# A change to a kernel

A Trainium2 kernel in raw Bass. Each change is traced through the code before it is run; then its result is given, and at the end why.

## The inputs

From the reference program:

~~~python
D_MODEL = 1024
BATCH = 1
SEQ = 512
DEPTH = 2
N_MIXERS = 2
HEAD_DIM_A = 64
DIL_GROUPS = ((128, 1), (512, 4), (2048, 16))
HEADS_PER_GROUP_A = 6
N_HEADS_A = HEADS_PER_GROUP_A * len(DIL_GROUPS)
WIDTH_A = N_HEADS_A * HEAD_DIM_A
N_BUCKETS = 32
T5_MAX_DISTANCE = 1024
N_HEADS_B = 16
QK_NOPE_DIM = 64
QK_ROPE_DIM = 32
V_HEAD_DIM = 64
Q_LORA_RANK = 256
KV_LORA_RANK = 128
WIDTH_B = N_HEADS_B * V_HEAD_DIM
IN_B = Q_LORA_RANK + KV_LORA_RANK + QK_ROPE_DIM + WIDTH_B
ROPE_THETA = 10000.0
Q_BLOCK = 128
DEPTH_A = (DEPTH + N_MIXERS - 1) // N_MIXERS
DEPTH_B = DEPTH // N_MIXERS
DEEPNORM_ALPHA = (2.0 * DEPTH) ** 0.25
DEEPNORM_BETA = (8.0 * DEPTH) ** -0.25
LN_EPS = 1e-5
RMS_EPS = 1e-6
NEG_INF = -1e30
N_META = 16
D_RNN = D_MODEL
LRU_HEADS = 16
LRU_HEAD_DIM = D_RNN // LRU_HEADS
CONV_A = 4
LRU_C = 8.0
D_CONV = D_MODEL
CONV_B = 3
N_GROUPS = 4
EXPERTS_PER_GROUP = 8
N_EXPERTS = N_GROUPS * EXPERTS_PER_GROUP
TOP_K = 2
D_EXPERT = D_MODEL // 2
BLK = 128
def setup_inputs(seed=0):
    out = dict(first_inputs(seed))
    for name, value in second_inputs(seed + 1).items():
        if name != "x":
            out[name + "_2"] = value
    return out
def setup_inputs(seed=0):
    import zlib
    import numpy as np
    out = dict(_drawn_inputs(seed))
    spreads = {}
    factors = {'c': 2.848,
     'rel_bias': 8.0,
     'ada_b': 8.0,
     'a_w_in': 4.845,
     'a_w_out': 6.33,
     'b_w_in': 2.958,
     'b_q_norm': 8.0,
     'b_w_uq': 8.0,
     'b_kv_norm': 8.0,
     'b_w_out': 2.967,
     'lru_conv_b_2': 3.353,
     'lru_b_a_2': 41.419,
     'lru_b_i_2': 21.352,
     'moe_b_group_2': 5.532,
     'moe_b_expert_2': 17.858}
    for name, (base, spread) in spreads.items():
        noise = np.random.default_rng([zlib.crc32(name.encode()), seed]).standard_normal(out[name].shape)
        drawn = base * np.exp(spread * noise) if base else spread * noise
        out[name] = __import__('jax').numpy.asarray(drawn.astype(out[name].dtype))
    for name, factor in factors.items():
        out[name] = (out[name] * factor).astype(out[name].dtype)
    return out
~~~

## The kernel

This version passes the check below. Parts that the changes do not touch are left out, as marked.

~~~python
from collections import deque
from contextlib import ExitStack
import numpy as np
import concourse.bass as bass
from concourse import mybir
F32 = mybir.dt.float32
BF16 = mybir.dt.bfloat16
I32 = mybir.dt.int32
U32 = mybir.dt.uint32
ALU = mybir.AluOpType
ACT = mybir.ActivationFunctionType
AX = mybir.AxisListType
P = 128
D = 1024
DC = D // P
S = 512
NT = S // P
META = 16
TM = META + S
# ... lines 20 to 34 left out
NE = 32
# ... lines 36 to 40 left out
HEAVY = 7
FIXED = 2
NBS = NE + HEAVY
# ... lines 44 to 65 left out
        step = dil // 4 if g == 2 else 1
# ... lines 67 to 89 left out
def plan_slabs():
# ... lines 91 to 103 left out
    out += [("sc_in", 0, (t, h)) for h in range(2) for t in (1, 2, 0)] + [("sc_out", 0, s) for s in range(2)]
    out += expert_stream(1)
    return out
STREAM = plan_slabs()
TURN = {k: n for n, k in enumerate(STREAM)}
def place_slabs():
    slot, use, prev, last, ring_at = [], [], [], {}, 0
    for n, (kind, l, at_) in enumerate(STREAM):
        if kind == "expert":
            if n == TURN[("expert", l, (0, 0))]:
# ... lines 114 to 133 left out
SC0 = P
LN0 = SC0 + 24
LNROWS = 80
# ... lines 137 to 144 left out
assert [c for _, c in BLOCKS] == [NBS - FIXED + i for i in range(FIXED)] + [c for g in range(HEAVY) for c in (
    2 * g, 2 * g + 1, *range(2 * HEAVY + 3 * g, 2 * HEAVY + 3 * g + 3))] + list(range(5 * HEAVY, NBS - FIXED))
LENT_BACK = sum(s <= LAST_LENT for s, _ in BLOCKS)
BLOCKS_TO = [sum(s <= t for s, _ in BLOCKS) for t in range(NE)]
assert len(BLOCKS) == NBS and sorted(c for _, c in BLOCKS) == list(range(NBS))
def routers_after(order, hold):
    after = [[order[i - 1]] if i else [] for i in range(len(order))]
# ... lines 152 to 154 left out
def with_router(out, l, order, hold=False):
    j = []
    for t, done_ in zip(order, routers_after(order, hold)):
        j += [f"{out}_{t}"] + [f"router{l}_{s}" for s in done_]
    return j + [f"router{l}_{order[-1]}", f"ranks{l}", f"order{l}", f"table{l}"]
ORDER_C = (0, 4, 1, 2, 3)
def plan_jobs():
# ... lines 162 to 172 left out
        j += [f"qr_{h}"] * (h % 4 == 0) + [f"kn_{h}", f"qn_{h}"]
    j += [f"outB_{t}" for t in range(NT)]
    for c in range(DC):
# ... lines 176 to 183 stand in the diff
for _i in range(10):
    FILL_A.setdefault(2 + 2 * _i, []).append(f"qkv1_{_i}")
    FILL_A.setdefault(26 + _i * 4 // 10, []).append(f"qkv2_{_i}")
for _i, (_l, _s) in enumerate(LATE_MODS):
    FILL_A.setdefault(MOD_AT[_i], []).append(f"mod{_l}_{_s}")
FILL_A[25] = ["gateb0"]
for _i in range(7):
# ... lines 191 to 196 stand in the diff
OUT = {n: i for i, n in enumerate(n for n in JOBS if n[:3] == "out")}
UNITS_A = [(0, 2 * c + i, n) for c in range(GC) for n in range(NT) for i in range(2)] + \
    [(g, h, None) for g in (1, 2) for h in range(HPG)]
# ... lines 200 to 205 left out
def build(nc, a, out):
    with ExitStack() as ctx:
        def sb(name, shape, dt=F32):
            return ctx.enter_context(nc.sbuf_tensor(name, shape, dt))
        def sem(name):
            return ctx.enter_context(nc.semaphore(name))
        ring = sb("ring", [P, RING * SLAB])
        arena = sb("arena", [P, 25600])
# ... lines 214 to 217 left out
        before = sb("before", [P, P], BF16)
        ones_h = sb("ones_h", [P, P], BF16)
        cols = sb("cols", [P, LN0 + LNROWS])
# ... lines 221 to 243 left out
        ps = ctx.enter_context(nc.psum_tensor("ps", [P, 8, 512], F32))
        def at(o, n):
            return arena[:, o:o + n]
        X = at(0, 5 * D).rearrange("p (t d) -> p t d", d=D)
        HT = at(6144, DC * TM).rearrange("p (c t) -> p c t", t=TM)
        R0 = 10368
        M0 = R0 + 1920
        qkv_at = [0, R0 + 4608]
        oT_a = at(R0, 9 * S).rearrange("p (c t) -> p c t", t=S)
# ... lines 253 to 257 left out
        q_g = [at(qkv_at[g % 2], GC * S).rearrange("p (c t) -> p c t", t=S) for g in range(GROUPS)]
        k_g = [at(qkv_at[g % 2] + 1536, GC * S).rearrange("p (c t) -> p c t", t=S) for g in range(GROUPS)]
        v_g = [at(qkv_at[g % 2] + 3072, NT * GW).rearrange("p (t f) -> p t f", f=GW) for g in range(GROUPS)]
        sg_a = at(qkv_at[1], 9 * S).rearrange("p (c t) -> p c t", t=S)
        rows_m = at(R0 + 9216, 3 * S).rearrange("p (g t) -> p g t", t=S)
        rows_d = at(R0 + 10752, 3 * S).rearrange("p (g t) -> p g t", t=S)
        rows_t = at(R0 + 12288, S)
        rows_s = at(R0 + 12800, S)
        vB = at(0, NT * D).rearrange("p (t f) -> p t f", f=D)
        sgB = at(R0, DC * S).rearrange("p (c t) -> p c t", t=S)
        qB = [at(R0 + 4096 + 512 * i, S) for i in range(4)]
        kB = [at(R0 + 8192 + 512 * i, S) for i in range(4)]
        q_swap = at(R0 + 10240, S)
        q_rope = at(R0 + 12288, S)
        fold4 = at(R0 + 8192, ROPE)
        kr_parts = at(R0 + 8704, S)
        krB = at(R0 + 6144, S)
        latB = at(R0 + 6656, 3 * S).rearrange("p (c t) -> p c t", t=S)
        rot = at(R0 + 11264, 2 * S).rearrange("p (c t) -> p c t", t=S)
        tmp_b = [at(R0 + 12288, S), at(R0 + 12800, S)]
        pt_b = [at(4096, 512), at(R0 + 14592, 512), at(4608, 512), at(R0 + 10752, 512)]
        oT_b = HT[:, :, META:TM]
        yT = at(R0, DC * TM).rearrange("p (c t) -> p c t", t=TM)
        sT = at(R0 + 4224, 2 * TM).rearrange("p (c t) -> p c t", t=TM)
        fold_meta = at(R0 + 7920, META)
# ... lines 283 to 288 left out
        tB = at(R0 + 13732, TM)
        xcs = [at(R0 + 8192 + TM * i, TM) for i in range(2)]
        NC_ = S + 2
# ... lines 292 to 297 stand in the diff
        hs = [at(M0 + 4608 + 256 * i, 256) for i in range(2)]
        hb = [at(M0 + 5120 + 256 * i, 256).rearrange("p (c h t) -> p h c t", c=2, h=2) for i in range(2)]
        yo = [at(M0 + 5632 + 512 * i, 512) for i in range(2)]
# ... lines 301 to 345 left out
        def dram(name, shape, dt=F32):
            return nc.dram_tensor(name, shape, dt, kind="Internal").ap()
        bvec = dram("bias_vectors", [HPG, 3, 512])
        x1_d = dram("x1_rows", [S, D])
        h_d = [dram(f"h_rows{l}", [(TM, S)[l], D]) for l in range(2)]
        ya_d = [dram(f"assignment_rows{l}", [2 * (TM, S)[l], D]) for l in range(2)]
# ... lines 352 to 364 left out
        vec_own, act_own = sem("vec_own"), sem("act_own")
# ... lines 366 to 368 left out
        turn_copied = [sem(f"turn_copied{h}") for h in range(2)]
# ... lines 370 to 373 left out
        factors_ready, yT_ready, silu_ready = sem("factors_ready"), sem("yT_ready"), sem("silu_ready")
# ... lines 375 to 390 left out
        gu_ready, tanh_ready, hs_ready, tg_ready, hb_ready, y_ready, yo_ready = (
            sem(n) for n in ("gu_ready", "tanh_ready", "hs_ready", "tg_ready", "hb_ready", "y_ready", "yo_ready"))
# ... lines 393 to 396 left out
        comb_done = sem("comb_done")
        gate_diags, summed_tile, bank_stats, row_scaled = (sem(n) for n in ("gate_diags", "summed_tile", "bank_stats", "row_scaled"))
        row_done = [sem(f"row_done{t}") for t in range(NT)]
# ... lines 400 to 405 stand in the diff
        def bank(name):
            return 2 * (JOB[name] % 2)
        def tokens(tile):
            return slice(0, META) if tile == 4 else slice(META + P * tile, META + P * (tile + 1))
        def rows_of(tile):
            return META if tile == 4 else P
        LN_TILES = [(l, t) for l, ts in ((0, range(4)), (1, range(4)), (2, ORDER_C), (3, (4, 0, 1, 2, 3)),
                                         (4, range(4)), (5, range(4))) for t in ts]
        LN = {k: i for i, k in enumerate(LN_TILES)}
# ... lines 415 to 418 left out
        COMBINED = {k: i for i, k in enumerate(k for k in LN_TILES if k[0] in (3, 5))}
        TURNED = {k: i for i, k in enumerate((k, t) for k in range(6) for t in (ORDER_C if k == 3 else ((4,) if 2 <= k <= 4 else ()) + (0, 1, 2, 3)))}
        def taken(eng, name):
            eng.wait_ge(proj_free[JOB[name] % 2], JOB[name] // 2 + 1)
        FIRST_TURNS = [(t, h) for pair in ((0, 1), (2, 3)) for h in range(2) for t in pair]
        def first_bank(t, h):
            return ps[:, 4 + 2 * (t % 2) + (h if t < 2 else 0), :]
        def ht_wait(eng, k):
            for h in range(2):
                eng.wait_ge(turn_copied[h], TURNED[(k, 3)] + 1)
        def turn_scales(k, t, c):
# ... lines 430 to 435 left out
            return cols[:, g:g + 1], cols[:, b:b + 1]
        def turned_whole(k, t):
            return k == 4 and t != 3
        def pair_rows(j):
            return P if 2 * j + 1 < NBS else CAP
        def turned_pair(n):
            return ps[:, 0:2, :].rearrange("p b (c t) -> p (b c) t", t=P)[:, :, 0:n]
        def turn_bank(n, h):
            return ps[:, 4 + 2 * (n % 2) + h, :]
        def done(eng, name):
            eng.wait_ge(proj_done, JOB[name] + 1)
# ... lines 447 to 465 left out
        block = ctx.enter_context(nc.Block())
        def consumed(turn):
            kind, l, s = STREAM[turn]
# ... lines 469 to 474 stand in the diff
                "wout_a": lambda: "outA_3",
                "win_b": lambda: ("lat_3", "sgB_3", "sgB_7")[s],
                "ukv": lambda: "kn_14", "uq": lambda: "qn_14",
# ... lines 478 to 484 stand in the diff
        def source(kind, l, s):
            def cols_(w, c0, n):
# ... lines 487 to 489 left out
            if kind == "ada":
                return cols_(a["ada_w"][l], 512 * s, 512)
            if kind == "win_a":
                return cols_(a["a_w_in"][0], WA * s[0] + GW * s[1], GW)
            if kind == "wout_a":
                return rows_(a["a_w_out"][0], 512 * s, min(512, WA - 512 * s))
            if kind == "win_b":
                lo = (0, 416, 928)[s]
                return cols_(a["b_w_in"][0], lo, (416, 512, 512)[s])
            if kind == "ukv":
                return rows_(a["b_w_ukv"][0], 0, KVL)
            if kind == "uq":
                return rows_(a["b_w_uq"][0], 0, QL)
            if kind == "wout_b":
                return rows_(a["b_w_out"][0], 512 * s, 512)
            if kind == "lru_in":
                return cols_(a["lru_w_in_2"][0], 512 * s, 512)
            if kind == "lru_out":
                return rows_(a["lru_w_out_2"][0], 512 * s, 512)
            if kind == "sc_in":
                return cols_(a["sc_w_in_2"][0], D * s[0] + 512 * s[1], 512)
# ... lines 511 to 517 left out
        def shaped(turn, c, n):
            return slab(turn)[:, 0:c * n].rearrange("p (c n) -> p c n", n=n)
        def expert_slab(turn, w):
            return shaped(turn, DC, FE) if w < 2 else shaped(turn, 2, 2 * D)
        def landed(eng, turn):
            eng.wait_ge(slab_landed[SLOT[turn]], 16 * USE[turn])
        def tail_at(t):
            return (0, 8, 16, 44)[t]
        def tail(t, i):
            c = tail_at(t) + i
# ... lines 528 to 533 stand in the diff
        def _(sp):
            def dense(turn):
                if PREV[turn] is not None:
                    sp.wait_ge(*consumed(PREV[turn]))
                src = source(*STREAM[turn])
                sp.dma_start(shaped(turn, src.shape[1], src.shape[2]), src).then_inc(slab_landed[SLOT[turn]], 16)
            def experts(l):
                chosen, first = {}, TURN[("expert", l, (0, 0))]
                for _, _, (at_, w) in expert_stream(l):
                    turn = TURN[("expert", l, (at_, w))]
# ... lines 544 to 546 left out
                        chosen[at_] = at_
                    elif w == 0:
                        chosen[at_] = sp.value_load(order_i[RANK[at_]:RANK[at_] + 1, 0:1], min_val=0, max_val=NE - 1)
# ... lines 550 to 556 stand in the diff
                        sp.wait_ge(h_out, 16 * (5 if l == 0 else 9))
                        sp.wait_ge(xe_landed[NPR * l % 2], 16 * (NPR * l // 2 + 1))
                    sp.dma_start(expert_slab(turn, w), expert_source(l, chosen[at_], w)).then_inc(slab_landed[SLOT[turn]], 16)
                if l == 0:
                    for turn in range(first + 3 * NE, first + 3 * NE + 2):
                        dense(turn)
                o, base = ov[l], first + RING - 1
                sp.wait_ge(y_ready, NBS * (l + 1))
# ... lines 565 to 585 left out
            e0, e1 = TURN[("expert", 0, (0, 0))], TURN[("expert", 1, (0, 0))]
# ... lines 587 to 604 left out
        def _(pe):
            count = [0]
            def begin(name, ahead=0):
# ... lines 608 to 611 left out
                return ps[:, 2 * (n % 2), :], ps[:, 2 * (n % 2) + 1, :]
# ... lines 613 to 615 left out
            def product(dst, pairs):
                for i, (w, m) in enumerate(pairs):
                    ins = pe.matmul(dst, w, m, start=i == 0, stop=i == len(pairs) - 1)
                return ins
            def turn_tile(k, t):
                n = TURNED[(k, t)]
                r = rows_of(t)
                for h in range(2):
                    if n >= 2:
                        pe.wait_ge(turn_copied[0], n - 1)
                        pe.wait_ge(turn_copied[1], n - 1)
# ... lines 627 to 656 left out
            def router(l):
                def tile(t):
                    n = TURNED[((3, 5)[l], t)]
                    for h in range(2):
                        pe.wait_ge(turn_copied[h], n + 1)
# ... lines 662 to 673 left out
            def start_early(jobs, k, t=2, lo=0, hi=SPLIT):
                for h in range(2):
                    pe.wait_ge(turn_copied[h], TURNED[(k, t)] + 1)
# ... lines 677 to 681 left out
            def feature_major(name, w, cols_, moving, m=P):
                lo = SPLIT if name in started else 0
                banks = started.pop(name) if name in started else begin(name)
                end(chunk(banks, w, cols_, moving, m, lo, TM))
            WHOLE = (META, TM)
# ... lines 687 to 693 left out
            def start_out(name, ahead, tile, y, parts, made=None):
                started[name] = begin(name, ahead)
                for k in range(len(parts) - 1):
                    if made:
                        pe.wait_ge(made, k + 1)
                    for h, b in enumerate(started[name]):
                        out_products(b, h, tile, y, parts, (k,))
# ... lines 701 to 877 left out
            turns = [TURN[("wout_a", 0, s)] for s in range(3)]
# ... lines 879 to 991 left out
            turns = [TURN[("wout_b", 0, s)] for s in range(2)]
# ... lines 993 to 1020 left out
            turns = [TURN[("lru_out", 0, s)] for s in range(2)]
# ... lines 1022 to 1031 left out
            def meta_out():
# ... lines 1033 to 1035 left out
                pe.matmul(b0[0:META, :], fold_meta, meta_parts[:, 0:512], start=True, stop=True).then_inc(half_out, 1)
                end(pe.matmul(b1[0:META, :], fold_meta, meta_parts[:, 512:D], start=True, stop=True))
            for k in range(DC - 1):
                pe.wait_ge(yT_ready, k + 1)
                meta_part(k)
            start_out("outC_0", 1, 0, lambda k: yT[:, k, tokens(0)], parts_c)
            pe.wait_ge(yT_ready, DC)
# ... lines 1043 to 1093 left out
            def block_in(l, n):
                B = NBS * l + n
                tg, tu = (TURN[("expert", l, (BLOCKS[n][0], w))] for w in range(2))
# ... lines 1097 to 1103 left out
                landed(pe, tg)
                wide(expert_slab(tg, 0), 0, rows_t, 2 + B % 2).then_inc(gate_done, 1)
                landed(pe, tu)
                wide(expert_slab(tu, 1), 1, rows_t, 2 + B % 2).then_inc(gu_ready, 1)
            def block_turn(l, n):
                B = NBS * l + n
# ... lines 1110 to 1113 left out
            def block_out(l, n):
                B = NBS * l + n
                td = TURN[("expert", l, (BLOCKS[n][0], 2))]
                landed(pe, td)
# ... lines 1118 to 1120 left out
                down(expert_slab(td, 2), hb[B % 2], 6 + B % 2).then_inc(y_ready, 1)
            def over_blocks(l):
                o, base = ov[l], TURN[("expert", l, (0, 0))] + RING - 1
# ... lines 1124 to 1143 left out
            def experts(l):
# ... lines 1145 to 1147 left out
                for n in range(NBS):
# ... lines 1149 to 1154 left out
                    if n % 2 and n + 3 < NBS:
                        turn_pair(l, (n + 3) // 2)
                block_out(l, NBS - 1)
                pe.wait_ge(yo_ready, NBS * (l + 1))
# ... lines 1159 to 1161 left out
            HALVES = ((META - 2, META - 2 + 257), (META - 2 + 257, TM))
            first = [(f"{n}_0", t, shaped(t, DC, 512), slice(0, P), HALVES)
                     for n, t in (("cg", TURN[("sc_in", 0, (1, 0))]), ("cv", TURN[("sc_in", 0, (2, 0))]))]
# ... lines 1165 to 1167 left out
            start_early(first, 4, 0, 0, META + P)
            turn_tile(4, 2)
            start_early(first, 4, 1, META + P, HALVES[1][0])
# ... lines 1171 to 1188 stand in the diff
            experts(1)
            pe.wait_ge(alpha_done, 9)
            for t in (1, 2):
                for h in range(2):
                    pe.matmul(ps[:, 2 * (t - 1) + h, :], ident[:], X[:, t, 512 * h:512 * h + 512], start=True, stop=False)
            pe.wait_ge(gate_diags, 4)
            for t in (1, 2):
                pe.wait_ge(yin_in[t], 32)
                for h in range(2):
                    for k in range(2):
                        ins = pe.matmul(ps[:, 2 * (t - 1) + h, :], gate_diag[:, t - 1, k, :], yin[t][:, k, 512 * h:512 * h + 512],
# ... lines 1200 to 1205 left out
        for u, (g, h, n) in enumerate(UNITS_A):
# ... lines 1207 to 1210 left out
        def halves(ap2):
            return ap2.rearrange("p (a b) -> p a b", a=2)
        def job_bank(name, n=512):
            return ps[:, bank(name), 0:n]
        def job_pair(name, n=512):
            return ps[:, bank(name):bank(name) + 2, 0:n]
        def col(name, i=0):
            return cols[:, PROWS[name] + i:PROWS[name] + i + 1]
# ... lines 1219 to 1223 left out
        def _(act):
            own = [0]
            def mark(ins):
                own[0] += 1
                ins.then_inc(act_own, 1)
            def settle():
                act.wait_ge(act_own, own[0])
            def free(ins, name):
                ins.then_inc(proj_free[JOB[name] % 2], 1)
            load_params(act, PARAMS)
            taken(act, "params")
            act.activation(csilu[:, 0, :], cols[:, PROWS["c"]:PROWS["c"] + DC], ACT.Tanh, scale=0.5).then_inc(lam_a, 1)
            act.wait_ge(lam_b, 1)
            mark(act.activation(lamc[:, 1, :], lamc[:, 0, :], ACT.Exp, scale=-1.0))
            settle()
# ... lines 1239 to 1246 left out
            def turn_copy(k, t):
                n = TURNED[(k, t)]
                r = rows_of(t)
                for h in range(2 if turned_whole(k, t) else 1):
                    act.wait_ge(turned, 2 * n + 1 + h)
                    src = turn_bank(n, h)
                    for c in range(4):
                        scale, bias = turn_scales(k, t, 4 * h + c)
                        ins = act.activation(HT[:, 4 * h + c, tokens(t)], src[:, r * c:r * (c + 1)], ACT.Identity, bias=bias, scale=scale)
                        if c < 3:
                            mark(ins)
                    ins.then_inc(turn_copied[h], 1)
            def normed_and_turned(k, l, order, lag=0):
                for i, t in enumerate(order):
# ... lines 1261 to 1299 left out
            def first_turn_copy(t, h):
                act.wait_ge(turned, FIRST_TURNS.index((t, h)) + 1)
                for c in range(4):
# ... lines 1303 to 1305 left out
                    if c == 2:
                        ins.then_inc(turn_copied[h], 1)
# ... lines 1308 to 1328 left out
            def silu_tanh(name, dst, n=512):
                done(act, name)
                act.activation(dst, job_bank(name, n), ACT.Tanh, scale=0.5).then_inc(silu_ready, 1)
            def pt_copy(U, pT):
# ... lines 1333 to 1336 left out
                act.activation(pT[U % 4][:, 0:w], ps[:, (6, 1)[U % 2], 0:w], ACT.Copy).then_inc(pt_copied, 1)
# ... lines 1338 to 1366 left out
            act.activation(at(R0 + 9216, 3 * S)[0:HPG, :], at(R0 + 9216, 3 * S)[0:HPG, :], ACT.Exp).then_inc(fac_exp, 1)
# ... lines 1368 to 1370 left out
            for c in range(3):
                done(act, f"lat_{c}")
                act.activation(sgB[:, c, :], job_bank(f"lat_{c}"), ACT.Square).then_inc(lat_sq, 1)
# ... lines 1374 to 1381 left out
            for i in range(4):
                act.activation(kB[i][NOPE:QW, :], krB[0:ROPE, :], ACT.Copy).then_inc(kr_ready, 1)
# ... lines 1384 to 1400 left out
            def rope_out(h):
                act.wait_ge(rotated, h // 4 + 1)
                r = ROPE * (h % 4)
                act.activation(qB[h % 4][NOPE:QW, :], q_rope[r:r + ROPE, :], ACT.Copy).then_inc(qr_ready, 1)
# ... lines 1405 to 1429 left out
            def lru_decay(c):
                if c >= 2:
                    act.wait_ge(yT_ready, c - 1)
# ... lines 1433 to 1442 left out
            for c in range(DC):
                done(act, f"uy_{c}")
                if c:
                    taken(act, f"uy_{c - 1}")
                act.activation(halves(tA), job_pair(f"uy_{c}", 264), ACT.Square).then_inc(gelu_sq, 1)
                act.wait_ge(gelu_in, c + 1)
                act.activation(tB, tB, ACT.Tanh, scale=GELU_C).then_inc(gelu_th, 1)
                done(act, f"ux_{c}")
                if c:
                    act.wait_ge(xc_ready, c)
                free(act.activation(halves(upad[:, 3:TM + 3]), job_pair(f"ux_{c}", 264), ACT.Copy), f"ux_{c}")
# ... lines 1454 to 1456 left out
            done(act, "metaC")
            free(act.activation(halves(meta_parts), job_pair("metaC"), ACT.Copy), "metaC")
            normed_and_turned(3, 2, ORDER_C, lag=1)
            def xet_copy(l, j):
                J, n = NPR * l + j, pair_rows(j)
                act.wait_ge(xt_done, J + 1)
                if J >= 2:
                    act.wait_ge(gu_ready, NBS * l + max(0, 2 * j - 2))
# ... lines 1465 to 1471 left out
            def gate_tanh(B):
# ... lines 1473 to 1475 left out
                act.activation(zg[B % 2], ps[:, 2 + B % 2, 0:256], ACT.Tanh, scale=0.5).then_inc(tanh_ready, 1)
            def yo_copy(B):
                act.wait_ge(y_ready, B + 1)
                if B >= 2:
                    act.wait_ge(yo_sent[B % 2], 16 * (B // 2))
                act.activation(yo[B % 2], ps[:, 6 + B % 2, :], ACT.Copy).then_inc(yo_ready, 1)
            def experts(l):
                xet_copy(l, 0)
                for B in range(NBS * l, NBS * (l + 1)):
                    gate_tanh(B)
                    if B == NBS * l:
                        xet_copy(l, 1)
                    if B > NBS * l:
                        yo_copy(B - 1)
                    n = B - NBS * l
                    if n % 2 and n + 3 < NBS:
                        xet_copy(l, (n + 3) // 2)
                yo_copy(NBS * (l + 1) - 1)
# ... lines 1494 to 1496 left out
                with act.If(n_over > 0):
                    for j in range(NOVER):
                        with act.If(n_over > j):
# ... lines 1500 to 1504 left out
                            act.activation(zg[0], ps[:, 2, 0:256], ACT.Tanh, scale=0.5).then_inc(o["t"], 1)
# ... lines 1506 to 1510 left out
                            act.activation(yo[0], ps[:, 6, :], ACT.Copy).then_inc(o["yo"], 1)
# ... lines 1512 to 1518 left out
                mark(act.activation(adr[:, 0:nt, 0:NG], adr[:, 0:nt, 0:NG], ACT.Exp))
                act.activation(sm[:, 5, 0:nt], sm[:, 4, 0:nt], ACT.Exp).then_inc(pg_exp, 1)
# ... lines 1521 to 1531 stand in the diff
            act.wait_ge(gate_diags, 4)
            mark(act.activation(tail(2, 3), eps_col, ACT.Sqrt))
            settle()
# ... lines 1535 to 1543 left out
        def _(vec):
            own = [0]
            def mark(ins):
                own[0] += 1
                ins.then_inc(vec_own, 1)
            def settle():
                vec.wait_ge(vec_own, own[0])
            def step(ins):
                mark(ins)
                settle()
            def free(ins, name):
                ins.then_inc(proj_free[JOB[name] % 2], 1)
            done(vec, "params")
            free(vec.tensor_copy(cols[:, 0:NROWS], job_bank("params", NROWS)), "params")
            taken(vec, "params")
            lam = cols[:, PROWS["lam"]:PROWS["lam"] + DC]
            vec.scalar_tensor_tensor(lamc[:, 0, :], lam, -1.0, lam, ALU.mult, ALU.max).then_inc(lam_b, 1)
            mark(vec.tensor_scalar(lamc[:, 3, :], lam, -1.0, 0.0, ALU.mult, ALU.max))
            for i, n in enumerate(("b_a", "b_i")):
                mark(vec.tensor_scalar(half_b[:, i, :], cols[:, PROWS[n]:PROWS[n] + DC], 0.5, None, ALU.mult))
            vec.wait_ge(lam_a, 1)
            step(vec.scalar_tensor_tensor(csilu[:, 0, :], csilu[:, 0, :], 1.0, cols[:, PROWS["c"]:PROWS["c"] + DC], ALU.add, ALU.mult))
# ... lines 1566 to 1570 left out
            def modulation_sum(l, s):
                turn = TURN[("ada", l, s)]
                w = shaped(turn, DC, 512)
                landed(vec, turn)
# ... lines 1575 to 1580 left out
            def modulation(l, s):
                name = f"mod{l}_{s}"
                done(vec, name)
                o = PROWS["ada_b"] + 24 * l + 4 * s
                free(vec.scalar_tensor_tensor(mod[:, l, 4 * s:4 * s + 4], job_bank(name, 4), 1.0 if s in (2, 3) else 0.0,
                                              cols[:, o:o + 4], ALU.add, ALU.add), name)
            def turn_copy(k, t):
                n = TURNED[(k, t)]
                r = rows_of(t)
                vec.wait_ge(turned, 2 * n + 2)
                if k == 4:
                    vec.wait_ge(turn_copied[1], n)
                src = turn_bank(n, 1)
                for c in range(4):
                    scale, bias = turn_scales(k, t, 4 + c)
                    ins = vec.tensor_scalar(HT[:, 4 + c, tokens(t)], src[:, r * c:r * (c + 1)], scale, bias, ALU.mult, ALU.add)
                    if c < 3:
                        mark(ins)
                ins.then_inc(turn_copied[1], 1)
            def finish_and_turn(k, order, finish, logits=None, choose=None, hold=False):
                after, pending = routers_after(order, hold), []
                for i, t in enumerate(order):
# ... lines 1603 to 1670 left out
            def mod_copy(i):
                vec.wait_ge(mod_row, i + 1)
                vec.tensor_copy(mod_rows[i], job_bank(f"mod0_{FIRST_MODS[i]}")).then_inc(mod_sum, 1)
# ... lines 1674 to 1680 left out
            def first_turn_copy(t, h):
                vec.wait_ge(turned, FIRST_TURNS.index((t, h)) + 1)
                for c in range(4):
# ... lines 1684 to 1686 left out
                    if c == 2:
                        ins.then_inc(turn_copied[h], 1)
# ... lines 1689 to 1789 left out
            vec.tensor_tensor(m_, spread(t_, 1, 3), m_, ALU.subtract).then_inc(fac_in, 1)
# ... lines 1791 to 1931 left out
            vec.tensor_reduce(fold_meta, ident[:].rearrange("p (g m) -> p m g", m=32)[:, 0:META, :], AX.X, ALU.add).then_inc(fold_meta_set, 1)
            settle()
            def lru_scan(c):
# ... lines 1935 to 1941 left out
                vec.scalar_tensor_tensor(yT[:, c, :], sT[:, c % 2, :], 0.25, yT[:, c, :], ALU.mult, ALU.mult).then_inc(yT_ready, 1)
            for c in range(DC):
# ... lines 1944 to 1947 left out
                vec.tensor_tensor(halves(tB), halves(tA), job_pair(name, 264), ALU.mult).then_inc(gelu_in, 1)
# ... lines 1949 to 1964 left out
            def route(l):
# ... lines 1966 to 1968 left out
                vec.tensor_tensor(sm[:, 4, 0:nt], e8[:, 0:nt, 1], e8[:, 0:nt, 0], ALU.subtract).then_inc(pg_in, 1)
# ... lines 1970 to 2030 left out
                vec.tensor_scalar(pair_tok[lo], slot_tok[lo, 0:NBS:2], 1, None, ALU.arith_shift_right).then_inc(tok_ready, 1)
                vec.tensor_scalar(pair_tok[hi, 0:NBS // 2], slot_tok[hi, 1:NBS:2], 1, None, ALU.arith_shift_right).then_inc(tok_ready, 1)
# ... lines 2033 to 2035 left out
                vec.tensor_scalar(slot_tok[lo, NBS:NBLK], slot_tok[lo, NBS:NBLK], 1, None, ALU.arith_shift_right).then_inc(tok_ready, 1)
# ... lines 2037 to 2043 left out
            def hidden(B):
                vec.wait_ge(tanh_ready, B + 1)
                z, b = zg[B % 2], 2 + B % 2
                vec.scalar_tensor_tensor(z, z, 1.0, ps[:, b, 0:256], ALU.add, ALU.mult).then_inc(zg_ready, 1)
# ... lines 2048 to 2050 left out
                vec.scalar_tensor_tensor(hs[B % 2], z, 0.5, ps[:, b, 256:512], ALU.mult, ALU.mult).then_inc(hs_ready, 1)
            def hidden_copy(B):
                if B >= 2:
                    vec.wait_ge(y_ready, B - 1)
                vec.wait_ge(tg_ready, B + 1)
                vec.tensor_copy(hb[B % 2], turned_hidden(4 + B % 2)).then_inc(hb_ready, 1)
            def experts(l):
# ... lines 2058 to 2069 left out
                vec.wait_ge(y_ready, NBS * (l + 1))
                with vec.If(n_over > 0):
                    for j in range(NOVER):
                        with vec.If(n_over > j):
                            vec.wait_ge(o["t"], j + 1)
                            vec.scalar_tensor_tensor(zg[0], zg[0], 1.0, ps[:, 2, 0:256], ALU.add, ALU.mult).then_inc(o["z"], 1)
                            vec.wait_ge(o["z"], j + 1)
                            vec.scalar_tensor_tensor(hs[0], zg[0], 0.5, ps[:, 2, 256:512], ALU.mult, ALU.mult).then_inc(o["hs"], 1)
# ... lines 2078 to 2097 left out
            def combine(l, t, between=None):
                n = COMBINED[(3 + 2 * l, t)]
# ... lines 2100 to 2106 left out
                settle()
                ins = vec.scalar_tensor_tensor(x, y[:, 1, :], gates[0:r, 1, t:t + 1], x, ALU.mult, ALU.add)
                if l == 0:
                    ins.then_inc(comb_done, 1)
                    vec.wait_ge(comb_done, n + 1)
# ... lines 2112 to 2122 left out
            def tile_statistics(t):
# ... lines 2124 to 2129 left out
                settle()
# ... lines 2131 to 2138 left out
            def tail_affine(t, first=0):
                for h in range(2):
                    s = slice(512 * h, 512 * h + 512)
                    if first == 0:
                        vec.wait_ge(normed, 2 * LN[(5, t)] + 2)
                        step(vec.tensor_tensor(X[:, t, s], X[:, t, s], lnp[:, 0, s], ALU.mult))
# ... lines 2145 to 2170 stand in the diff
            experts(1)
            gates_spread()
            combine(1, 0)
# ... lines 2174 to 2182 left out
            tail_affine(1, first=1)
# ... lines 2184 to 2186 left out
        def _(pool):
            own = [0]
            def mark(ins):
                own[0] += 1
                ins.then_inc(pool_own, 1)
            def settle():
                pool.wait_ge(pool_own, own[0])
# ... lines 2194 to 2196 left out
            settle()
# ... lines 2198 to 2208 left out
            settle()
            for e in range(FIXED):
                mark(pool.memset(key_bias[:, e:e + 1], -1e6 * (e + 1)))
                settle()
            mark(pool.memset(upper[CAP:P, :], 1.0))
            settle()
            mark(pool.iota(group_of[:], pattern=[[1, NG], [0, EPG]], base=0, channel_multiplier=0, allow_small_or_imprecise_dtypes=True))
            settle()
            taken(pool, "toep1")
            taken(pool, "toep2")
            landed(pool, TURN[("ada", 0, FIRST_MODS[-1])])
# ... lines 2220 to 2230 left out
            def affine(l, t):
# ... lines 2232 to 2235 left out
                pool.wait_ge(turned, 2 * TURNED[(l + 1, 3 if l == 3 else t)] + 2)
                mark(pool.tensor_tensor(x, x, lnp[0:r, 0, :], ALU.mult))
                settle()
                pool.tensor_tensor(x, x, lnp[0:r, 1, :], ALU.add).then_inc(ln_done, 1)
                pool.wait_ge(ln_done, LN_DONE[(l, t)])
            done(pool, "fac_8")
# ... lines 2242 to 2261 left out
            pool.dma_start(meta_x[0:META, :], a["meta_tokens_2"]).then_inc(meta_in, 16)
# ... lines 2263 to 2279 left out
            pool.wait_ge(yT_ready, DC)
# ... lines 2281 to 2325 left out
            def experts(l):
# ... lines 2327 to 2333 left out
                for n in range(NBS):
# ... lines 2335 to 2337 left out
                    if l == 0 and n == LENT_BACK:
                        pool.wait_ge(*consumed(max(t for t in range(len(STREAM)) if SLOT[t] == LENT and STREAM[t][1] == 0)))
                        pool.dma_start(X[0:META, 4, :], h_d[0][S:TM, :]).then_inc(meta_back, 16)
# ... lines 2341 to 2348 left out
                with pool.If(n_over > 0):
                    for j in range(NOVER):
                        with pool.If(n_over > j):
                            gather_rows(l, slot_tok[0:CAP, NBS + j:NBS + j + 1], xe[0][0:CAP]).then_inc(o["x"], 16)
                            pool.wait_ge(o["yo"], j + 1)
                            scatter_rows(l, NBS + j, yo[0]).then_inc(o["out"], 16)
# ... lines 2355 to 2411 left out
~~~

## The check

Each version is built for the chip and then run in the instruction-level simulator with its race detector on. The run must end, and the outputs must be finite and agree with the reference within bounds. A version can fail by a data race, a semaphore race, a deadlock, NaN or inf, wrong values, a read of memory that it has not written, or a refusal by the build. The simulator fills memory that was never written with NaN and refuses most reads of bytes that still belong to an earlier tile. The race detector takes semaphore waits and drains, with what follows from them, as order. Queue order serves between TensorE's matmuls and transposes, except in the row-tile case below; on another engine it does not order a compute instruction's write after an earlier compute instruction's read, whatever the distance. It also counts as data races, when nothing orders them, two engines on one PSUM bank and 32-partition quadrant, reads included; two matmuls from different row tiles of one tiling mode into one bank and quadrant; and two Pool instructions in which different Q7 cores both read or both write the same 16 partitions, the cores being counted from each operand's start partition. A wait on an engine's compute instruction covers its earlier compute instructions. Most reads of SBUF or PSUM bytes last written under another tensor's name are refused, padding included.

## Change 1, to the kernel above

~~~diff
--- before.py
+++ after.py
@@ -176,8 +176,7 @@
         j += [f"uy_{c}", f"ux_{c}"] + ([f"ra_{c - 1}", f"ri_{c - 1}"] if c else [])
     j += ["ra_7", "ri_7"]
     j += ["metaC"] + with_router("outC", 0, ORDER_C, hold=True)
-    for c in range(DC):
-        j += [f"cg_{c}", f"cv_{c}", f"bg_{c}"]
+    j += ["cg_0", "cv_0"]
     j += with_router("outD", 1, (0, 1, 2, 3))
     return j
 FILL_A = {}
@@ -191,6 +190,9 @@
     FILL_A.setdefault(32 + _i * 4 // 7, []).append(f"sgA_{_i}")
 for _g in range(2):
     FILL_A[33 + _g] += [f"negmax{_g}", f"den{_g}"]
+SEVEN = 7
+SC_PAIRS = [p for c in range(DC) for p in [("conv", c)] * (c > 0) + [("gate", c - 1)] * (c % 2)]
+SC_PAIR = {p: i for i, p in enumerate(SC_PAIRS)}
 JOBS = plan_jobs()
 JOB = {n: i for i, n in enumerate(JOBS)}
 assert len(JOB) == len(JOBS)
@@ -292,6 +294,11 @@
         zT = at(R0, DC * S).rearrange("p (c t) -> p c t", t=S)
         zpad = [at(R0 + 4224 + 528 * i, NC_) for i in range(2)]
         cgs = [at(R0 + 5280 + 528 * i, NC_) for i in range(2)]
+        SH = NC_ // 2
+        token_sum = [at(R0 + 6336 + 4 * SH * i, 4 * SH).rearrange("p (c t) -> p c t", t=SH) for i in range(4)]
+        weight_sum = [[at(o + 512 * i, 512).rearrange("p (c n) -> p c n", n=P) for i in range(3)] for o in (R0 + 11136, R0 + 10448)]
+        weight_sum[1][1:] = [at(5120 + 512 * i, 512).rearrange("p (c n) -> p c n", n=P) for i in range(2)]
+        part_sum = [at(R0 + 13520 + 264 * i, SH) for i in range(3)]
         xe = [at(M0 + D * i, D) for i in range(2)]
         xeT = [at(M0 + 2048 + 1024 * i, 1024).rearrange("p (c t) -> p c t", t=P) for i in range(2)]
         zg = [at(M0 + 4096 + 256 * i, 256) for i in range(2)]
@@ -400,6 +407,9 @@
         ov = [{n: sem(f"over_{n}{l}") for n in ("w", "x", "xt", "xc", "g", "t", "z", "hs", "tg", "h", "y", "yo", "out")}
               for l in range(2)]
         out_sent = sem("out_sent")
+        weights_summed, tokens_summed = sem("weights_summed"), sem("tokens_summed")
+        seven_done, first_kept, seven_read = sem("seven_done"), sem("first_kept"), sem("seven_read")
+        rows_gated = sem("rows_gated")
         def slab(turn):
             s = SLOT[turn]
             return ring[:, s * SLAB:(s + 1) * SLAB] if s < RING else at((R0 + 8576, 8192, 4096)[s - RING], SLAB)
@@ -469,6 +479,8 @@
             if kind == "expert":
                 at_, w = s
                 return (gate_done, gu_ready, y_ready)[w], NBS * l + BLOCKS_TO[at_]
+            if kind == "sc_in":
+                return seven_done, SEVEN * (SC_PAIR[("conv", 3 + 4 * s[1]) if s[0] else ("gate", 2 + 4 * s[1])] + 1)
             last = {
                 "ada": lambda: f"mod{l}_{s}",
                 "win_a": lambda: f"qkv{s[1]}_{(2, 5, 9)[s[0]]}" if s[0] < 3 else f"sgA_{3 * s[1] + 2}",
@@ -478,7 +490,6 @@
                 "wout_b": lambda: "outB_3",
                 "lru_in": lambda: f"{'ux' if s > 1 else 'uy'}_{3 + 4 * (s % 2)}",
                 "lru_out": lambda: "outC_3",
-                "sc_in": lambda: f"{('bg', 'cg', 'cv')[s[0]]}_{3 + 4 * s[1]}",
                 "sc_out": lambda: "outD_3",
             }[kind]()
             return proj_done, JOB[last] + 1
@@ -528,6 +539,17 @@
             return spec[:, c:c + 1]
         def tail_rows(t):
             return ps[:, 2 * (t - 1):2 * t, :].rearrange("p b f -> p (b f)") if t in (1, 2) else X[:, t, :]
+        def weight_parts(j):
+            kind, c = SC_PAIRS[j]
+            turns = [TURN[("sc_in", 0, (t, c // 4))] for t in ((1, 2) if kind == "conv" else (0, 0))]
+            columns = [c % 4, c % 4 + (kind == "gate")]
+            (a11, a12), (a21, a22) = [[shaped(t, DC, 512)[:, 4 * h:4 * h + 4, P * n:P * (n + 1)] for h in range(2)]
+                                      for t, n in zip(turns, columns)]
+            return turns, a11, a12, a21, a22, *weight_sum[j % 2]
+        def token_parts():
+            return [HT[:, 4 * h:4 * h + 4, META - 2 + SH * n:META - 2 + SH * (n + 1)] for h in range(2) for n in range(2)]
+        def seven_bank(j, i):
+            return ps[:, (SEVEN * j + i + 4) % 8, 0:SH]
         def SENT(l, par):
             return 16 * ((NBS * (l + 1) + 1 - par) // 2)
         @block.sync
@@ -550,7 +572,7 @@
                     if PREV[turn] is not None:
                         sp.wait_ge(*consumed(PREV[turn]))
                     if turn == first + RING:
-                        sp.wait_ge(*((yT_ready, DC) if l == 0 else (comb_done, COMBINED[(3, 3)] + 1)))
+                        sp.wait_ge(*((yT_ready, DC) if l == 0 else (seven_done, SEVEN * len(SC_PAIRS))))
                     if turn == first + RING + 1:
                         done(sp, f"router{l}_3")
                     if turn == first + RING + 2:
@@ -1171,18 +1193,43 @@
             turn_tile(4, 3)
             start_early(first, 4, 2, HALVES[1][0], SPLIT)
             ht_wait(pe, 4)
-            for c in range(DC):
-                for t, name in ((1, "cg"), (2, "cv"), (0, "bg")):
-                    turn = TURN[("sc_in", 0, (t, c // 4))]
-                    landed(pe, turn)
-                    feature_major(f"{name}_{c}", shaped(turn, DC, 512), slice(P * (c % 4), P * (c % 4 + 1)),
-                                  HALVES if t else WHOLE)
+            for name, turn, w, cols_, moving in first:
+                feature_major(name, w, cols_, moving)
+            b11, b12, b21, b22 = token_parts()
+            t1, t2, t3, t4 = token_sum
+            def seven_products(j):
+                turns, a11, a12, a21, a22, s1, s2, s4 = weight_parts(j)
+                for t in turns:
+                    landed(pe, t)
+                for i, (w, m, summed) in enumerate(((a11, b11, 0), (a12, b21, 0), (s2, t2, 2), (s1, t1, 1), (s4, b22, 0),
+                                                    (a21, t3, 3), (a22, t4, 4))):
+                    if i == 0 and j >= 2:
+                        pe.wait_ge(seven_read, 6 * (j - 1))
+                    if i == 1 and j:
+                        pe.wait_ge(first_kept, j)
+                    if i >= 2 and j:
+                        pe.wait_ge(seven_read, 6 * (j - 1) + (1, 2, 5, 5, 5)[i - 2])
+                    if j == 0 and i == 4:
+                        taken(pe, "cg_0")
+                    if j == 0 and i == 6:
+                        taken(pe, "cv_0")
+                    if j == 1 and i == 0:
+                        taken(pe, "cv_0")
+                    if i == 2:
+                        pe.wait_ge(weights_summed, j + 1)
+                    if j == 0 and summed:
+                        pe.wait_ge(tokens_summed, summed)
+                    product(seven_bank(j, i), [(w[:, k, :], m[:, k, :]) for k in range(4)]).then_inc(seven_done, 1)
+            for j in range(len(SC_PAIRS)):
+                seven_products(j)
             turns = [TURN[("sc_out", 0, s)] for s in range(2)]
             for t in turns:
                 landed(pe, t)
-            taken(pe, "bg_6")
-            taken(pe, "bg_7")
+            pe.wait_ge(first_kept, len(SC_PAIRS))
+            pe.wait_ge(seven_read, 6 * len(SC_PAIRS))
             parts_d = [(shaped(turns[k // 4], 4, D), k % 4) for k in range(DC)]
+            start_out("outD_0", 0, 0, lambda k: zT[:, k, 0:P], parts_d, rows_gated)
+            pe.wait_ge(rows_gated, DC)
             out_and_turn(5, range(NT), lambda t, middle: token_major(f"outD_{t}", t, lambda k: zT[:, k, P * t:P * (t + 1)], parts_d, middle),
                          router(1))
             route(1)
@@ -1521,11 +1568,13 @@
             route(0)
             experts(0)
             combined_and_turned(4, 3, (4, 0, 1, 2, 3))
-            for c in range(DC):
-                done(act, f"cg_{c}")
-                if c >= 2:
-                    taken(act, f"cv_{c - 2}")
-                free(act.activation(halves(cgs[c % 2]), job_pair(f"cg_{c}", 257), ACT.Copy), f"cg_{c}")
+            done(act, "cg_0")
+            free(act.activation(halves(cgs[0]), job_pair("cg_0", SH), ACT.Copy), "cg_0")
+            for j in range(len(SC_PAIRS)):
+                act.wait_ge(seven_done, SEVEN * j + 1)
+                if j >= 2:
+                    act.wait_ge(seven_read, 6 * (j - 1))
+                act.activation(part_sum[j % 2], seven_bank(j, 0), ACT.Copy).then_inc(first_kept, 1)
             normed_and_turned(5, 4, range(NT))
             route(1)
             experts(1)
@@ -2145,26 +2194,72 @@
                     else:
                         vec.wait_ge(row_scaled, h + 1)
                     vec.tensor_tensor(X[:, t, s], X[:, t, s], lnp[:, 1, s], ALU.add).then_inc(row_done[t], 1)
+            def weights_sum(j):
+                turns, a11, a12, a21, a22, s1, s2, s4 = weight_parts(j)
+                for t in turns:
+                    landed(vec, t)
+                if j >= 2:
+                    vec.wait_ge(seven_done, SEVEN * (j - 1))
+                step(vec.tensor_tensor(s1, a21, a22, ALU.add))
+                mark(vec.tensor_tensor(s2, s1, a11, ALU.subtract))
+                mark(vec.tensor_tensor(a21, a11, a21, ALU.subtract))
+                settle()
+                vec.tensor_tensor(s4, a12, s2, ALU.subtract).then_inc(weights_summed, 1)
+            def tokens_sum():
+                b11, b12, b21, b22 = token_parts()
+                t1, t2, t3, t4 = token_sum
+                for h in range(2):
+                    vec.wait_ge(turn_copied[h], TURNED[(4, 3)] + 1)
+                for i, (to, x, y) in enumerate(((t1, b12, b11), (t2, b22, t1), (t3, b22, b12), (t4, b21, t2))):
+                    vec.wait_ge(tokens_summed, i)
+                    vec.tensor_tensor(to, x, y, ALU.subtract).then_inc(tokens_summed, 1)
+            def seven_sums(j, first, second):
+                u, v = part_sum[j % 2], part_sum[2]
+                (c11, c12), (c21, c22) = ((x[:, 0:SH], x[:, SH:NC_]) for x in (first, second))
+                vec.wait_ge(first_kept, j + 1)
+                for i, (to, x, n) in enumerate(((c11, u, 1), (u, u, 2), (v, u, 3), (c12, v, 4), (u, u, 5), (c22, u, 3), (c21, u, 6))):
+                    vec.wait_ge(seven_done, SEVEN * j + n + 1)
+                    settle()
+                    ins = vec.tensor_tensor(to, x, seven_bank(j, n), ALU.add)
+                    if i == 2:
+                        mark(ins)
+                    else:
+                        ins.then_inc(seven_read, 1)
+                        vec.wait_ge(seven_read, 6 * j + (i + 1 if i < 2 else i))
+            def convolved(c):
+                z, y = zpad[c % 2], zT[:, c, :]
+                tap = lambda k: cols[:, SC0 + 8 * k + c:SC0 + 8 * k + c + 1]
+                step(vec.tensor_scalar(y, z[:, 0:S], tap(0), None, ALU.mult))
+                for k in (1, 2):
+                    step(vec.scalar_tensor_tensor(y, z[:, k:S + k], tap(k), y, ALU.mult, ALU.add))
             route(0)
             experts(0)
+            vec.wait_ge(y_ready, NBS)
+            weights_sum(0)
             order = (4, 0, 1, 2, 3)
             for i, t in enumerate(order):
                 combine(0, t, (lambda: scaled(order[i - 1])) if i else None)
             scaled(3)
             turn_copy(4, 3)
-            for c in range(DC):
-                z = zpad[c % 2]
-                taken(vec, f"cg_{c}")
-                done(vec, f"cv_{c}")
-                free(vec.tensor_tensor(halves(z), halves(cgs[c % 2]), job_pair(f"cv_{c}", 257), ALU.mult), f"cv_{c}")
-                taken(vec, f"cv_{c}")
-                y = zT[:, c, :]
-                tap = lambda k: cols[:, SC0 + 8 * k + c:SC0 + 8 * k + c + 1]
-                step(vec.tensor_scalar(y, z[:, 0:S], tap(0), None, ALU.mult))
-                for k in (1, 2):
-                    step(vec.scalar_tensor_tensor(y, z[:, k:S + k], tap(k), y, ALU.mult, ALU.add))
-                done(vec, f"bg_{c}")
-                free(vec.tensor_tensor(y, y, job_bank(f"bg_{c}"), ALU.mult), f"bg_{c}")
+            tokens_sum()
+            taken(vec, "cg_0")
+            done(vec, "cv_0")
+            free(vec.tensor_tensor(halves(zpad[0]), halves(cgs[0]), job_pair("cv_0", SH), ALU.mult), "cv_0")
+            taken(vec, "cv_0")
+            convolved(0)
+            for j, (kind, c) in enumerate(SC_PAIRS):
+                if j + 1 < len(SC_PAIRS):
+                    weights_sum(j + 1)
+                if kind == "conv":
+                    seven_sums(j, cgs[c % 2], zpad[c % 2])
+                    step(vec.tensor_tensor(zpad[c % 2], cgs[c % 2], zpad[c % 2], ALU.mult))
+                    convolved(c)
+                else:
+                    seven_sums(j, cgs[0], cgs[1])
+                    for i in range(2):
+                        y = zT[:, c + i, :]
+                        vec.tensor_tensor(y, y, cgs[i][:, 2:NC_], ALU.mult).then_inc(rows_gated, 1)
+                    vec.wait_ge(rows_gated, c + 2)
             clear_routing()
             finish_and_turn(5, range(NT), lambda t, h: residual(4, t, f"outD_{t}", h), logits(1), choose(1, range(NT)))
             route(1)
~~~

### Trace

1. Hunks in order.
- Job plan: the 24 jobs cg/cv/bg become `cg_0`, `cv_0`.
- `SC_PAIRS`: 11 pairs, conv1, gate0, conv2, conv3, gate2, conv4, conv5, gate4, conv6, conv7, gate6.
- Arena views: `token_sum` R0+6336..10448, `weight_sum[0]` R0+11136..12672, `weight_sum[1]` R0+10448..10960 and 5120..6144, `part_sum` R0+13520..14312.
- Six new semaphores.
- `consumed` for `sc_in` moves to `seven_done`.
- Helpers: `weight_parts`, `token_parts`, `seven_bank`.
- SP: the gate at `first + RING` for l=1 becomes `seven_done` 77.
- PE: `seven_products`, then an early `outD_0`.
- ACT: copies product 0 into `part_sum`.
- DVE: weight sums, token sums, result sums, convolution and gating.

2. Is the algebra right? s1=a21+a22, s2=s1-a11, a21 becomes a11-a21, s4=a12-s2. t1=b12-b11, t2=b22-t1, t3=b22-b12, t4=b21-t2. Products are P0=a11·b11, P1=a12·b21, P2=s2·t2, P3=s1·t1, P4=s4·b22, P5=s3·t3, P6=a22·t4. The sums give c11=P0+P1, u=P0+P2, v=u+P3, c12=v+P4, u=u+P5, c22=u+P3, c21=u+P6. That is Winograd's form, with the sign of P6 taken by t4, so additions alone suffice.

3. Do shapes and halves match? SH=257, NC_=514. n=0 covers tokens 14..270 and n=1 tokens 271..527. `c11`/`c12` fill `first`, `c21`/`c22` fill `second`. For conv, `first` is cg into `cgs` and `second` is cv into `zpad`. For gate, features c and c+1 go to `cgs[0]` and `cgs[1]`, read from column 2 for 512 tokens. Each product's 257 fp32 values fit one 2 KiB bank.

4. Does any product overwrite an unread bank? The bank is (7j+i+4)%8, so the previous user is (j-1,i-1), or (j-2,6) for i=0.
- i=0: `seven_read` 6(j-1) covers all of j-2.
- i=1: `first_kept` j covers ACT's read of (j-1,0).
- i=2: needs bank (j-1,1), read 1; waits for +1.
- i=3: needs read 2; waits for +2.
- i=4: bank (j-1,3) is read twice, last by read 5; waits for +5.
- i=5 and 6: need reads 3 and 4; wait for +5.

For j=5, i=4 the bank is 43%8=3; its last user is g=31, which is (4,3), read 5 of pair 4, threshold 29. The line `(1, 2, 5, 5, 5)[i - 2]` gives 24+5=29, which is exact.

5. First trip: j=0 uses banks 4,5,6,7,0,1,2, and (1,0) uses bank 3. Banks 4-7 follow `ht_wait(pe, 4)`. Bank 0 follows `taken(pe, "cg_0")`, bank 2 `taken(pe, "cv_0")`. This needs an even index for `cg_0`. The start of `plan_jobs` is left out, so that parity cannot be formed here. Replacing 24 jobs by 2 leaves the parity of the `outD` jobs unchanged.

6. DVE result sums. `u` is read by i=0 and overwritten by i=1 after `seven_read` 6j+1. `v` is marked, and i=3 calls `settle()` before reading it; the same settle covers i=2's read of `u` before i=4 rewrites it. The later waits are 6j+3, +4, +5, +6, agreeing with six increments, because i=2 does not increment. ACT rewrites `part_sum[j%2]` only after `seven_read` 6(j-1), the end of pair j-2.

7. In-place a21: is the overwritten weight needed elsewhere? A conv pair changes only its own column c%4 of turn (2,h), and a gate pair changes the odd column of turn (0,h). `cg_0`/`cv_0` read column 0, while pair 0 changes column 1. The `step` on s1 finishes its read of a21, and `settle()` precedes s4's increment. PE reads the changed a21 only at i=5, after `weights_summed` j+1. Buffer set j%2 is rewritten after `seven_done` 7(j-1), when pair j-2 is complete.

8. Token sums: DVE waits for both `turn_copied` counts. t2 waits for count 1 and t4 for count 3. PE waits 2,1,3,4 for t2,t1,t3,t4. `token_sum` overlaps `zg`, `hs`, `hb`, `yo`, but is written after every combine. Row input there follows the scatters; the exact input lines are left out.

9. Could a slab wait cycle arise? `weights_sum(5)` needs sc_in (1,1) and (2,1) before `seven_sums(4)`. Suppose SP waits for gate2, `seven_done` 35. PE pair 4 needs at most `seven_read` 23 and DVE has given 24, so 35 is reached. In general `weights_sum(j+1)` waits for pair j-1, whose reads and sums are already supplied. SP's wait for 77 follows the dense sc loads in the stream, so it withholds none of those slabs.

10. Slab reuse: turns (1,h),(2,h) are released after conv 3+4h and (0,h) after gate 2+4h, their last pairs. DVE's reads and writes of those slabs come before `weights_summed`, hence before the products from i=2 on. The lent slab at R0+8576..12672 holds sums until 77; PE has then finished reading them. The other lent slabs keep the later router and `h_out` gates.

11. The early `weights_sum(0)` writes R0+11136..12672 before the combines. `vec.wait_ge(y_ready, NBS)` closes PE's reads of the expert slab there. Might `yin` lie in those bytes? The old gate used `comb_done` for this slab, which suggests that something in it is read during combine. The allocation of `yin` is left out, so no overlap can be asserted. Of the older views at `part_sum`, `tB` at R0+13732 is printed; other lines are left out. Its slab loads (1,0),(2,0) are issued inside SP's experts(0), before the combines, so there is no cycle.

12. Gating and output. convolved(c) steps every write. Gate rows c, c+1 are multiplied and `rows_gated` c+2 is awaited before `cgs` is rewritten. Counts reach 2,4,6,8. `start_out` waits k+1 for k=0..6, then `pe.wait_ge(rows_gated, DC)` covers row 7. Before it, `first_kept` 11 and `seven_read` 66 clear all banks. Both banks' earlier jobs are freed, by ACT for `cg_0` and DVE for `cv_0`.

13. Operand rules: each DVE sum takes one PSUM input at most, the rest are SBUF tensors starting at partition 0, so no cross-quadrant pair arises. GpSimd gains no PSUM operand. The Trainium skill says the DVE drain does not make a same-engine read-after-write safe; every dependent pair here has a settle or a semaphore wait.

14. Weighing. The bank rotation, counts, algebra and buffer turns all close. The riskiest new access is DVE's early write of `weight_sum[0]` in the lent slab; its printed guard is `vec.wait_ge(y_ready, NBS)`. What remains open is the unseen place of `yin` and the parity of `cg_0`; either would show as a data race. No printed line gives a fault, so a pass is expected.

Verdict before the run: it passes the check (chance of passing: 71 in 100).

### Result

The version passed the check. It also gave the right result on a Trainium2 chip.

## Why change 1 passed

A near version failed with a data race:

~~~text
RaceCondition: Single-core race (core 0)
WRITE(arena) without proper synchronization with prior op WRITE(arena) which is Activation instruction #756, but this WRITE is only synchronized with Activation instructions through #754.
Prior Instruction I-14040 : ACT Activation wait:S[yo_sent0]>=304 out=[dt.float32@arena_set+17920:[[25600, 128], [1, 512]]] in=[dt.float32@ps_set+3072:[[4096, 128], [1, 512]], 0, 1, 0] func=ActivationFunctionType.Copy  update:S[yo_ready]++1
[cut]
~~~

From that version to this one:

~~~diff
--- before.py
+++ after.py
@@ -296,6 +296,6 @@
         cgs = [at(R0 + 5280 + 528 * i, NC_) for i in range(2)]
         SH = NC_ // 2
-        token_sum = [at(R0 + 8560 + 4 * SH * i, 4 * SH).rearrange("p (c t) -> p c t", t=SH) for i in range(4)]
-        weight_sum = [[at(o + 512 * i, 512).rearrange("p (c n) -> p c n", n=P) for i in range(3)] for o in (R0 + 6336, R0 + 7872)]
+        token_sum = [at(R0 + 6336 + 4 * SH * i, 4 * SH).rearrange("p (c t) -> p c t", t=SH) for i in range(4)]
+        weight_sum = [[at(o + 512 * i, 512).rearrange("p (c n) -> p c n", n=P) for i in range(3)] for o in (R0 + 11136, R0 + 10448)]
         weight_sum[1][1:] = [at(5120 + 512 * i, 512).rearrange("p (c n) -> p c n", n=P) for i in range(2)]
         part_sum = [at(R0 + 13520 + 264 * i, SH) for i in range(3)]
@@ -2219,5 +2219,5 @@
                 vec.wait_ge(first_kept, j + 1)
                 for i, (to, x, n) in enumerate(((c11, u, 1), (u, u, 2), (v, u, 3), (c12, v, 4), (u, u, 5), (c22, u, 3), (c21, u, 6))):
-                    vec.wait_ge(seven_done, SEVEN * j + max(n, i) + 1 if i < 6 else SEVEN * (j + 1))
+                    vec.wait_ge(seven_done, SEVEN * j + n + 1)
                     settle()
                     ins = vec.tensor_tensor(to, x, seven_bank(j, n), ALU.add)
@@ -2235,4 +2235,5 @@
             route(0)
             experts(0)
+            vec.wait_ge(y_ready, NBS)
             weights_sum(0)
             order = (4, 0, 1, 2, 3)
~~~

The easiest place to break is `weights_sum(0)`, which DVE runs before the combines. With `R0` = 10368, `yo[0]` starts at `M0 + 5632` = 17920, exactly the message's offset. The wait `yo_sent0` >= 304 gives `B` = 38, the last of layer 0's 39 blocks, so the prior write is `yo_copy(38)` on ACT.

In the near version `weight_sum[0][2]`, the destination of `s4`, covers 17728..18240 and overlaps `yo[0]` in 17920..18240. The message cuts off the second write; the `s4` subtraction is likely.

The placement `(R0 + 11136, R0 + 10448)` prevents this: set 0 is now 21504..23040, clear of both `yo` buffers (17920..18944). `token_sum` now covers the `yo` bytes, but `tokens_sum()` runs after every combine.

The added `vec.wait_ge(y_ready, NBS)` does not order the ACT copy. `y_ready` is raised by PE, and `yo_copy` itself waits for it. DVE's `experts` also already prints `vec.wait_ge(y_ready, NBS * (l + 1))`. That wait does cover PE's use of an expert slab in the lent region.

The rule comes from the check: two engines' writes to the same bytes need a semaphore order. The near version on a chip: not run.

The trace in hindsight. The forecast was right. Step 11 picked the decisive early write and closed its conflict with PE, but never compared it with `yo_copy`; step 8 noted the `yo` overlap for `token_sum` only. The reasons therefore cover the real risk in part.

Step 1 is false in "R0+13520..14312": the last `part_sum` view starts at R0+14048, is 257 long, and ends at R0+14305.

Steps 5 and 11 left the parity of `cg_0` and the place of `yin` open on left-out lines. The pass shows no reported race from either, without printing their values. Step 8's "Row input there follows the scatters" also rested on left-out lines. The bank rotation and thresholds recount correctly, 29 at j=5, i=4 included.

To carry over. When scratch is placed over retired buffers and written early, compare its byte range with every engine's last access there; a semaphore raised by the matmul does not cover the ACT copy that waits on that same semaphore.
